# A change to a kernel

A Trainium2 kernel in Tile for eight cores. Each change is traced through the code before it is run; then its result is given, and at the end why.

## The inputs

From the reference program:

~~~python
D_MODEL = 2048
BATCH = 1
SEQ = 256
DEPTH = 1
MIX_WIDTH = D_MODEL
ATTN_WIDTH = MIX_WIDTH // 2
SSM_WIDTH = MIX_WIDTH - ATTN_WIDTH
HEAD_DIM = 64
N_Q_HEADS = ATTN_WIDTH // HEAD_DIM
KV_RATIO = 8
N_KV_HEADS = N_Q_HEADS // KV_RATIO
KV_DIM = N_KV_HEADS * HEAD_DIM
WINDOW = 128
SSM_GROUP = 16
N_SSM_GROUPS = SSM_WIDTH // SSM_GROUP
STATE = 64
IN_COLS = ATTN_WIDTH + 2 * KV_DIM + SSM_WIDTH
D_FF = ((8 * D_MODEL // 3 + 255) // 256) * 256
CONV_WIDTH = 3
EPS = 1e-6
NEG = -1e30
kernel_name = "hybrid_swa_s5_convffn_sandwich_adaln"
~~~

The reference program's inputs, by name, type and shape, before any split over the cores:

~~~text
x: bfloat16 [1, 256, 2048]
c: bfloat16 [1, 2048]
w_ada: bfloat16 [1, 2048, 12288]
b_ada: bfloat16 [1, 12288]
g_pre_mix: bfloat16 [1, 2048]
g_post_mix: bfloat16 [1, 2048]
w_in: bfloat16 [1, 2048, 2304]
attn_sinks: bfloat16 [1, 16]
lam_re: bfloat16 [1, 64, 64]
lam_im: bfloat16 [1, 64, 64]
log_step: bfloat16 [1, 64]
ssm_b_re: bfloat16 [1, 64, 64, 16]
ssm_b_im: bfloat16 [1, 64, 64, 16]
ssm_c_re: bfloat16 [1, 64, 16, 64]
ssm_c_im: bfloat16 [1, 64, 16, 64]
ssm_d: bfloat16 [1, 64, 16]
w_glu: bfloat16 [1, 1024, 1024]
g_attn_out: bfloat16 [1, 1024]
g_ssm_out: bfloat16 [1, 1024]
w_out: bfloat16 [1, 2048, 2048]
g_pre_ffn: bfloat16 [1, 2048]
g_post_ffn: bfloat16 [1, 2048]
w_up: bfloat16 [1, 2048, 11264]
conv_w: bfloat16 [1, 3, 11264]
conv_b: bfloat16 [1, 11264]
w_down: bfloat16 [1, 5632, 2048]
~~~

## The kernel

This version passes the check below. Parts that the changes do not touch are left out, as marked.

~~~python
import math
from concourse import mybir
import concourse.bass as bass
BF = mybir.dt.bfloat16
F32 = mybir.dt.float32
ALU = mybir.AluOpType
ACTF = mybir.ActivationFunctionType
AX = mybir.AxisListType
M8 = ("core_a", "core_b", "hbm")
EPS = 1e-6
MAGIC = 12582912.0
TWO_PI = 6.283185
def input_shard_spec():
    return {
        "attn_sinks": (None, M8),
        "lam_re": (None, M8, None),
        "lam_im": (None, M8, None),
        "log_step": (None, M8),
        "ssm_b_re": (None, M8, None, None),
        "ssm_b_im": (None, M8, None, None),
        "ssm_c_re": (None, M8, None, None),
        "ssm_c_im": (None, M8, None, None),
# ... lines 23 to 27 left out
def kernel(tc, ins, outs):
    nc = tc.nc
    V, A, G, T, SY = nc.vector, nc.scalar, nc.gpsimd, nc.tensor, nc.sync
    pid = SY.partition_id()
    pidv = V.partition_id()
    out = outs[0]
    def dep(inst, on):
        tc.add_manual_dep(
            inst.ins, on.ins.name,
            mybir.DependencyInfo(mybir.DependencyClass.Sync, mybir.DependencyReason.DATA),
            reason="load order",
        )
# ... lines 40 to 42 left out
    ):
        def bank(name, dt=F32, shape=None):
            shape = shape or [128, 512 if dt == F32 else 1024]
            return PS.tile(shape, dt, name=name, tag="b")
        am = P.tile([128, 8, 4], F32, name="am")
        ar = P.tile([128, 8, 6], F32, name="ar")
        ag = P.tile([128, 8, 2], F32, name="ag")
        zg = P.tile([128, 8, 256], BF, name="zg")
        qs = P.tile([128, 8, 4], F32, name="qs")
        rM = [P.tile([128, 8, 256], BF, name=f"rM{i}") for i in range(2)]
        hg = P.tile([128, 8, 2, 256], BF, name="hg")
        yg = [P.tile([p_, 8, 256], BF, name=f"yg{i}") for i, p_ in enumerate((128, 64, 64))]
# ... lines 55 to 58 left out
        ) as cc:
            sem = list(cc.sems)
            def gather(dst, src, i):
                cc.remote_dma_broadcast_einops(dst, src, remote_sem=sem[i], repeat="R p f -> S p R f")
                cc.wait_inc(sem[i], 16, acquire=[dst])
            def scatter(dst, src, i):
                cc.remote_dma_broadcast_einops(dst, src, remote_sem=sem[i], rearrange="R p S f -> S p R f")
                cc.wait_inc(sem[i], 16, acquire=[dst])
            with tc.sbuf_pool(name="early", bufs=1) as E:
                vecs = E.tile([128, 128], BF, name="vecs")
                lam = E.tile([8, 3, 64], BF, name="lam")
                wam = E.tile([128, 16, 512], BF, name="wam")
                x_sb = E.tile([128, 2, 2048], BF, name="x_sb")
                wu_ = E.tile([128, 16, 128], BF, name="wu_")
                wkv = E.tile([128, 16, 256], BF, name="wkv")
                wq = E.tile([128, 16, 128], BF, name="wq")
                hT = E.tile([128, 16, 256], BF, name="hT")
                wout = E.tile([128, 2, 2048], BF, name="wout")
                wglu = E.tile([128, 8, 128], BF, name="wglu")
                war = E.tile([128, 16, 768], BF, name="war")
                xo = E.tile([32, 2048], BF, name="xo")
                cvec = P.tile([88, 2, 64], BF, name="cvec")
                wgf = P.tile([128, 16, 256], BF, name="wgf")
                xr = ins["x"][0].rearrange("(n p) f -> p n f", p=128)
                SY.dma_start(x_sb[:, 0], xr[:, 0])
                A.dma_start(lam[:, 1], ins["lam_im"][0])
                SY.dma_start(lam[:, 0], ins["lam_re"][0])
                A.dma_start(lam[:, 2, 0:1], ins["log_step"][0].rearrange("(g o) -> g o", o=1))
                SY.dma_start(vecs[0:16], ins["c"][0].rearrange("(k p) -> k p", p=128))
                SY.dma_start(x_sb[:, 1], xr[:, 1])
                wadr = ins["w_ada"][0].rearrange("(k p) n -> p k n", p=128)
                for q in range(4):
                    SY.dma_start(wam[:, 4 * q:4 * q + 4], wadr[:, 4 * q:4 * q + 4, bass.ds(pid * 512, 512)])
                badav = E.tile([96, 128], BF, name="badav")
                SY.dma_start(badav[:], ins["b_ada"][0].rearrange("(k p) -> k p", p=128))
                SY.dma_start(vecs[16:32], ins["g_pre_mix"][0].rearrange("(k p) -> k p", p=128))
                dvec = E.tile([128, 1], BF, name="dvec")
                vec2 = E.tile([128, 128], BF, name="vec2")
                sinkb = E.tile([128, 2], BF, name="sinkb")
                win = ins["w_in"][0].rearrange("(k p) n -> p k n", p=128)
                wu_ld = []
                for q in range(4):
                    wu_ld.append(SY.dma_start(wu_[:, 4 * q:4 * q + 4], win[:, 4 * q:4 * q + 4, bass.ds(pid * 128 + 1280, 128)]))
                ident = P.tile([128, 128], BF, name="ident")
                G.memset(ident[:], 1.0)
                G.affine_select(ident[:], ident[:], pattern=[[-1, 128]], compare_op=ALU.is_equal, fill=0.0, base=0, channel_multiplier=1)
                braw = E.tile([128, 2, 4, 16], BF, name="braw")
                G.dma_start(braw[:, 0], ins["ssm_b_re"][0].rearrange("(gp g2) p h -> (g2 p) gp h", g2=2))
                G.dma_start(braw[:, 1], ins["ssm_b_im"][0].rearrange("(gp g2) p h -> (g2 p) gp h", g2=2))
                NB = 64
                iot = E.tile([128, NB], mybir.dt.int32, name="iot")
                G.iota(iot[:], pattern=[[1, NB]], base=0, channel_multiplier=0)
                iotf = E.tile([128, NB], F32, name="iotf")
                G.tensor_copy(iotf[:], iot[:])
                craw = E.tile([128, 2, 2, 64], BF, name="craw")
                for i, nme in enumerate(("ssm_c_re", "ssm_c_im")):
                    G.dma_start(craw[:, i, 0], ins[nme][0].rearrange("g h p -> (g h) p"))
                sel = E.tile([128, 2, 64], BF, name="sel")
                mh = P.tile([128, 1], F32, name="mh")
                V.memset(mh[:], -0.5)
                wz = P.tile([128, 512], BF, name="wz")
                V.memset(wz[:], 0.0)
                epst = P.tile([128, 1], F32, name="epst")
                V.memset(epst[:], EPS)
                dum = P.tile([128, 2], F32, name="dum")
                V.memset(dum[:], 0.5)
                eb = E.tile([128, 2, 4, 4, 2, 16], BF, name="eb")
                V.memset(eb[:], 0.0)
                ce = E.tile([128, 2, 4, 2, 16], BF, name="ce")
                V.memset(ce[:], 0.0)
                for d in range(2):
                    V.tensor_copy(sel[:, d], ident[:, bass.ds((pidv // 4) * 64, 64)])
                identf = E.tile([8, 8], F32, name="identf")
                V.tensor_copy(identf[:], ident[0:8, 0:8])
                ca = E.tile([128, 2, 4, 4, 2, 16], BF, name="ca")
                V.memset(ca[:], 0.0)
                uz = E.tile([128, 4, 4, 64], BF, name="uz")
                V.memset(uz[:], 0.0)
                kt_sb = E.tile([128, 4, 128], BF, name="kt_sb")
                V.memset(kt_sb[:], 0.0)
                on2 = E.tile([128, 2], BF, name="on2")
# ... lines 140 to 142 left out
                on1 = E.tile([128, 1], BF, name="on1")
                V.memset(on1[:], 1.0 / 1024)
                mask = E.tile([128, 3, 128], BF, name="mask")
                V.memset(mask[:], 0.0)
                ones = E.tile([128, 128], BF, name="ones")
                V.memset(ones[:], 1.0)
                o2048 = P.tile([128, 128], BF, name="o2048")
                V.memset(o2048[:], 1.0 / 2048)
                def table(fn):
                    A.activation(dum[:, 1:2], dum[:, 0:1], fn)
                def warm(n):
                    wps_ = bank("warm")
                    for _ in range(n):
                        T.matmul(wps_[:], lhsT=ident[:], rhs=wz[:], start=True, stop=True)
                table(ACTF.Tanh)
                dt = E.tile([8, 1], F32, name="dt")
                A.activation(dt[:], lam[:, 2, 0:1], ACTF.Exp)
                lf = E.tile([8, 4, 2, 64], F32, name="lf")
# ... lines 161 to 168 left out
                lt = E.tile([128, 4, 4], F32, name="lt")
# ... lines 170 to 172 left out
                vps = bank("vps", BF)
                T.transpose(vps[:, 0:16], vecs[0:16, :], ident[0:16, 0:16])
                warm(6)
                cT = E.tile([128, 16], F32, name="cT")
                V.tensor_copy(cT[:], vps[:, 0:16])
                fr = E.tile([128, 4, 4], F32, name="fr")
# ... lines 179 to 183 left out
                NA = 20 + 4 * NB
                ang = E.tile([128, 2, NA], F32, name="ang")
                rnd = E.tile([128, 2, NA], F32, name="rnd")
                pw = E.tile([128, 4, 5], F32, name="pw")
                p4 = E.tile([128, 4], F32, name="p4")
                p4r = E.tile([128, 4], F32, name="p4r")
                ssq = E.tile([128, 2], F32, name="ssq")
                xrs = E.tile([128, 2], F32, name="xrs")
                mg = E.tile([128, 4, 5], F32, name="mg")
                cth = E.tile([128, 16], F32, name="cth")
                cact = P.tile([128, 16], BF, name="cact")
# ... lines 195 to 217 left out
                bl = E.tile([128, 2, 4, 16], F32, name="bl")
                blt = E.tile([128, 2, 2, 4, 16], F32, name="blt")
# ... lines 220 to 222 left out
                G.tensor_tensor(bl[:, 1], blt[:, 0, 1], blt[:, 1, 0], ALU.subtract)
                G.dma_start(dvec[:], ins["ssm_d"][0].rearrange("g (h o) -> (g h) o", o=1))
                G.dma_start(vec2[0:1], ins["g_attn_out"][:, :])
                G.dma_start(vec2[1:2], ins["g_ssm_out"][:, :])
                dec = E.tile([128, 2, 4, 64], F32, name="dec")
                for i in range(2):
                    G.tensor_copy(dec[:, i], mg[:, :, 4:5].broadcast_to([128, 4, 64]))
                G.memset(dec[:, :, :, 0:1], 0.0)
                xp = E.tile([128, 2, 4, 64], BF, name="xp")
                G.memset(xp[:, :, :, 0:1], 0.0)
                sc = E.tile([128, 2, NA], F32, name="sc")
                pam = bank("pam")
                def ada_mix(k0, k1):
                    for k in range(k0, k1):
                        for m in range(4):
                            T.matmul(pam[:, m:m + 1], lhsT=wam[:, k, 128 * m:128 * m + 128], rhs=cact[:, k:k + 1], start=(k == 0 and m == 0), stop=(k == 15), skip_group_check=True)
                def x_tr(n, q):
                    tp = bank("tp", BF, [128, 8, 128])
                    for k in range(8):
                        T.transpose(tp[:, k], x_sb[:, n, 128 * (8 * q + k):128 * (8 * q + k) + 128], ident[:])
                    dst = hT[:, 8 * q:8 * q + 8, 128 * n:128 * n + 128]
                    if (n, q) == (1, 0):
                        V.tensor_copy(dst, tp[:])
                    else:
                        A.copy(dst, tp[:])
                warm(1)
                x_tr(0, 0)
# ... lines 250 to 252 left out
                ak = E.tile([128, 2, 4, 5], F32, name="ak")
                V.tensor_tensor(ak[:, 0], mg[:], sc5[:, 1], ALU.mult)
                V.tensor_tensor(ak[:, 1], mg[:], sc5[:, 0], ALU.mult)
                gk = E.tile([128, 2, 4, 4], F32, name="gk")
                V.tensor_tensor(gk[:], ak[:, :, :, 1:5], ak[:, :, :, 0:4], ALU.subtract)
                tb = E.tile([128, 4, 4, 4, 16], F32, name="tb")
                S4 = [128, 4, 4, 16]
                def bk(ap):
                    return ap.rearrange("p g k -> p k g").unsqueeze(3).broadcast_to(S4)
                def bb(i):
                    return bl[:, i].unsqueeze(1).broadcast_to(S4)
# ... lines 264 to 274 left out
                s4 = E.tile([128, 4], F32, name="s4")
                A.copy(s4[:], pam[:, 0:4])
                gather(am[:], s4[:], 0)
                for d in range(2):
                    s = slice(64 * d, 64 * d + 64)
                    e = G if d else V
                    V.tensor_tensor(eb[s, 0, :, :, d], tb[s, 0], tb[s, 1], ALU.subtract)
                    e.tensor_tensor(eb[s, 1, :, :, d], tb[s, 2], tb[s, 3], ALU.add)
                dep(wu_ld[2], tb_i)
                A.copy(craw[:, :, 1], craw[:, :, 0])
                vps2 = bank("vps2", BF)
                T.transpose(vps2[:, 0:96], badav[:], ident[0:96, 0:96])
                T.transpose(vps2[:, 96:128], vecs[0:32, :], ident[0:32, 0:32])
                badaT = P.tile([128, 96], F32, name="badaT")
                gT = P.tile([128, 128], F32, name="gT")
                A.copy(badaT[:], vps2[:, 0:96])
                A.copy(gT[:, 0:32], vps2[:, 96:128])
                g_pre, g_post, g_pre2, g_post2 = (gT[:, 16 + 16 * i:32 + 16 * i] for i in range(4))
                for i in (0, 2):
# ... lines 294 to 297 left out
                for i in range(2):
                    T.transpose(cps[:, 128 * i:128 * i + 128], craw[:, i].rearrange("p d s -> p (d s)"), ident[:])
                warm(2)
                cst = E.tile([128, 2, 4, 16], BF, name="cst")
                for d in range(2):
                    s = slice(64 * d, 64 * d + 64)
                    src = cps[s, 0:256].rearrange("p (i gp g2 h) -> p i gp g2 h", i=2, gp=4, g2=2)[:, :, :, d]
                    A.copy(cst[s], src)
                    A.copy(ce[s, 0, :, d], src[:, 0])
                    A.mul(ce[s, 1, :, d], src[:, 1], -1.0)
                SY.dma_start(wkv[:], win[:, :, 1024:1280])
                SY.dma_start(wq[:], win[:, :, bass.ds(pid * 128, 128)])
                for i, nme in enumerate(("g_post_mix", "g_pre_ffn", "g_post_ffn")):
                    SY.dma_start(vec2[32 + 16 * i:48 + 16 * i], ins[nme][0].rearrange("(k p) -> k p", p=128))
                SY.dma_start(wglu[:], ins["w_glu"][0].rearrange("(k p) n -> p k n", p=128))
                SY.dma_start(sinkb[:], ins["attn_sinks"][0:1, :].broadcast_to([128, 2]))
                wo = ins["w_out"][0]
                SY.dma_start(wout[:, 0], wo[bass.ds(pid * 128, 128), :])
                war_ld = []
                def ld_war(q):
                    war_ld.append(SY.dma_start(war[:, q], wadr[:, q, bass.ds(pid * 768 + 4096, 768)]))
                for q in range(4):
                    ld_war(q)
                wout1_ld = SY.dma_start(wout[:, 1], wo[bass.ds(pid * 128 + 1024, 128), :])
                SY.dma_start(xo[:], ins["x"][0][bass.ds(pid * 32, 32), :])
                for q in range(4, 16):
                    ld_war(q)
                amv = E.tile([128, 32], F32, name="amv")
                V.tensor_tensor(amv[:], am[:].rearrange("p r f -> p (r f)"), badaT[:, 0:32], ALU.add)
                a1 = E.tile([128, 16], F32, name="a1")
                V.scalar_tensor_tensor(a1[:], amv[:, 16:32], 1.0, g_pre, ALU.add, ALU.mult)
                for k in range(16):
                    e = (0, 1, 0, 2, 0, 1, 0, 2, 0, 1, 0, 2, 0, 1, 0, 0)[k]
                    if e == 1:
                        A.activation(hT[:, k], hT[:, k], ACTF.Identity, bias=amv[:, k:k + 1], scale=a1[:, k:k + 1])
                    else:
                        (G if e else V).tensor_scalar(hT[:, k], hT[:, k], a1[:, k:k + 1], amv[:, k:k + 1], ALU.mult, ALU.add)
                wps = [bank(f"wps{i}", BF, [128, 4, 128]) for i in range(2)]
                wb = E.tile([128, 2, 4, 128], BF, name="wb")
                for i in range(2):
                    for k in range(4):
                        T.transpose(wps[i][:, k], eb[:, i, k].rearrange("p g d h -> p (g d h)"), ident[:])
                pu = bank("pu", F32, [128, 256])
                for k in range(16):
                    T.matmul(pu[:], lhsT=wu_[:, k], rhs=hT[:, k], start=(k == 0), stop=(k == 15))
                A.copy(wb[:, 0], wps[0][:])
                V.tensor_copy(wb[:, 1], wps[1][:])
                kt_ps = bank("kt_ps", F32, [128, 4, 128])
# ... lines 346 to 348 left out
                rc = E.tile([128, 256], BF, name="rc")
                G.tensor_copy(rc[:], sc[:, 1, 20:])
                tcx = E.tile([128, 4, 4, 4, 16], F32, name="tcx")
                def ba(i):
                    return ak[:, i, :, 1:5].rearrange("p g k -> p k g").unsqueeze(3).broadcast_to(S4)
                def bc(i):
                    return cst[:, i].unsqueeze(1).broadcast_to(S4)
# ... lines 356 to 359 left out
                for d in range(2):
                    s = slice(64 * d, 64 * d + 64)
                    G.tensor_tensor(ca[s, 0, :, :, d], tcx[s, 0], tcx[s, 1], ALU.subtract)
                    G.tensor_tensor(tcx[s, 3], tcx[s, 3], tcx[s, 2], ALU.add)
                    G.tensor_scalar(ca[s, 1, :, :, d], tcx[s, 3], -1.0, None, ALU.mult)
                u = E.tile([128, 4, 64], BF, name="u")
                A.copy(u[:], pu[:].rearrange("p (c j) -> p j c", j=4))
                for gp in range(4):
                    sl = slice(32 * gp, 32 * gp + 32)
                    (A.copy if gp == 3 else V.tensor_copy)(uz[sl, gp], u[sl])
                rs_ = E.tile([128, 2, 256], BF, name="rs_")
                A.copy(rs_[:, 0], sc[:, 0, 20:])
                A.mul(rs_[:, 1], sc[:, 0, 20:], -1.0)
                dvf = E.tile([128, 1], F32, name="dvf")
                V.tensor_copy(dvf[:], dvec[:])
                dgD = E.tile([128, 128], BF, name="dgD")
                V.tensor_scalar(dgD[:], ident[:], dvf[:, 0:1], None, ALU.mult)
                pw_ = [bank(f"pw{i}", F32, [128, 4, 64]) for i in range(2)]
                for i in range(2):
                    for j in range(4):
                        T.matmul(pw_[i][:], lhsT=wb[:, i, 3 - j], rhs=uz[:, :, j], start=(j == 0), stop=(j == 3))
                pwb = E.tile([128, 2, 256], BF, name="pwb")
                for i in range(2):
                    A.copy(pwb[:, i], pw_[i][:].rearrange("p g c -> p (g c)"))
                for gp in range(4):
                    sl = slice(32 * gp, 32 * gp + 32)
                    A.copy(kt_sb[sl, :, sl], kt_ps[sl, :, sl])
                table(ACTF.Gelu_apprx_tanh)
                pk = bank("pk", F32, [128, 256])
                for k in range(16):
                    T.matmul(pk[:], lhsT=wkv[:, k, 0:128], rhs=hT[:, k], start=(k == 0), stop=(k == 15))
                kb = E.tile([128, 256], BF, name="kb")
                A.copy(kb[:], pk[:])
                kT = E.tile([128, 256], BF, name="kT")
                pq = bank("pq", F32, [128, 256])
                for k in range(16):
                    T.matmul(pq[:], lhsT=wq[:, k], rhs=hT[:, k], start=(k == 0), stop=(k == 15))
                    if k == 7:
                        pk2 = bank("pk2", F32, [128, 256])
                        T.matmul(pk2[:], lhsT=sel[:].rearrange("p d c -> p (d c)"), rhs=kb[:], start=True, stop=True)
                        A.copy(kT[:], pk2[:])
                        vps3 = bank("vps3", BF)
                        T.transpose(vps3[:, 0:80], vec2[0:80, :], ident[0:80, 0:80])
                        A.copy(gT[:, 32:80], vps3[:, 32:80])
                        A.copy(gT[:, 80:82], vps3[:, 0:2])
                qT = E.tile([128, 256], BF, name="qT")
                A.mul(qT[:], pq[:], 0.125)
                t1 = E.tile([128, 2, 256], BF, name="t1")
                t2 = E.tile([128, 2, 256], BF, name="t2")
# ... lines 409 to 413 left out
                wr = E.tile([128, 512], BF, name="wr")
                V.tensor_tensor(wr[:], t1[:].rearrange("p i n -> p (i n)"), t2[:].rearrange("p i n -> p (i n)"), ALU.add)
                xs = E.tile([128, 2, 256], BF, name="xs")
                V.tensor_tensor_scan(xs[:].rearrange("p i n -> p (i n)"), dec[:].rearrange("p i g c -> p (i g c)"), wr[:], 0.0, ALU.mult, ALU.add)
                t3 = E.tile([128, 2, 4, 64], BF, name="t3")
                t4 = E.tile([128, 2, 4, 64], BF, name="t4")
# ... lines 420 to 428 left out
                for gp in range(4):
                    s = slice(32 * gp, 32 * gp + 32)
                    for j in range(4):
                        for i in range(2):
                            T.matmul(py[s, j], lhsT=ca[:, i, j, gp].rearrange("p d h -> p (d h)"), rhs=xp[:, i, gp], start=False, stop=(i == 1), skip_group_check=True, tile_position=(0, 32 * gp))
                z = E.tile([128, 256], BF, name="z")
# ... lines 435 to 438 left out
                sinkf = E.tile([128, 2], F32, name="sinkf")
                mx = E.tile([128, 2, 2], F32, name="mx")
                ngm = E.tile([128, 2, 2], F32, name="ngm")
                rsum = E.tile([128, 2, 2], F32, name="rsum")
                es = E.tile([128, 2, 2], F32, name="es")
                rinv = E.tile([128, 2, 2], F32, name="rinv")
                attn = E.tile([128, 256], BF, name="attn")
                pss = []
                for hh in range(2):
                    b = slice(64 * hh, 64 * hh + 64)
                    ps = bank(f"pss{hh}")
                    pss.append(ps)
                    T.matmul(ps[:, 0:384], lhsT=ident[:], rhs=mask[:].rearrange("p a b -> p (a b)"), start=True, stop=False, skip_group_check=True)
                    T.matmul(ps[:, 0:128], lhsT=qT[b, 0:128], rhs=kT[b, 0:128], start=False, stop=True, skip_group_check=True)
                    T.matmul(ps[:, 128:384], lhsT=qT[b, 128:256], rhs=kT[b, 0:256], start=False, stop=True, skip_group_check=True)
# ... lines 454 to 456 left out
                pr = E.tile([128, 2, 384], BF, name="pr")
                for hh in range(2):
# ... lines 459 to 461 left out
                    V.tensor_scalar(ngm[:, hh], mx[:, hh], -1.0, None, ALU.mult)
                    for n, (c0, c1) in enumerate(cuts):
                        A.activation(pr[:, hh, c0:c1], pss[hh][:, c0:c1], ACTF.Exp, bias=ngm[:, hh, n:n + 1], accum_out=rsum[:, hh, n:n + 1])
                V.tensor_tensor(es[:], sb2, mx[:], ALU.subtract)
                A.activation(es[:], es[:], ACTF.Exp)
                zh = E.tile([128, 256], BF, name="zh")
# ... lines 468 to 472 left out
                vv = E.tile([128, 2, 2, 64], BF, name="vv")
                for d in range(2):
                    V.tensor_copy(vv[:, :, d], pv[:, :, bass.ds((pidv // 4) * 64, 64)])
                pT = E.tile([128, 2, 3, 128], BF, name="pT")
                def p_tr(hh):
                    tp = bank("tpp", BF, [128, 3, 128])
                    for q in range(3):
                        T.transpose(tp[:, q], pr[:, hh, 128 * q:128 * q + 128], ident[:])
                    V.tensor_copy(pT[:, hh], tp[:])
                p_tr(0)
# ... lines 483 to 486 left out
                gth = E.tile([128, 256], BF, name="gth")
                A.activation(gth[:], pg[:], ACTF.Tanh, scale=0.5)
                rinv2 = E.tile([128, 2, 2], F32, name="rinv2")
# ... lines 490 to 492 left out
                dgr = E.tile([128, 2, 2, 64], F32, name="dgr")
                G.tensor_copy(dgr[:], rinv[:].rearrange("p h n -> p n h").unsqueeze(3).broadcast_to([128, 2, 2, 64]))
                ssm = E.tile([128, 256], BF, name="ssm")
                sqs = [E.tile([128, 256], BF, name=f"sq{i}") for i in range(2)]
                for hh in range(2):
                    b = slice(64 * hh, 64 * hh + 64)
                    po = bank("po", F32, [128, 256])
                    T.matmul(po[:, 0:128], lhsT=vv[:, 0].rearrange("p d c -> p (d c)"), rhs=pT[:, hh, 0], start=True, stop=True)
                    T.matmul(po[:, 128:256], lhsT=vv[:, 0].rearrange("p d c -> p (d c)"), rhs=pT[:, hh, 1], start=True, stop=False)
                    T.matmul(po[:, 128:256], lhsT=vv[:, 1].rearrange("p d c -> p (d c)"), rhs=pT[:, hh, 2], start=False, stop=True)
                    if hh:
                        A.copy(attn[b], po[b])
                    else:
                        V.tensor_copy(attn[b], po[b])
                V.scalar_tensor_tensor(ssm[:], gth[:], 1.0, zh[:], ALU.add, ALU.mult)
# ... lines 508 to 516 left out
                st = E.tile([128, 4], F32, name="stk")
                sth = E.tile([128, 2, 2], F32, name="sth")
# ... lines 519 to 526 left out
                def ada_rest(k0, k1):
                    for k in range(k0, k1):
                        for m in range(6):
                            T.matmul(par[:, m:m + 1], lhsT=war[:, k, 128 * m:128 * m + 128], rhs=cact[:, k:k + 1], start=(k == 0 and m == 0), stop=(k == 15), skip_group_check=True)
                xops = bank("xops", BF, [128, 16, 32])
                for kt in range(16):
                    T.transpose(xops[:, kt], xo[:, 128 * kt:128 * kt + 128], ident[0:32, 0:32])
                xoT = P.tile([128, 2, 256], BF, name="xoT")
                ada_rest(0, 2)
                warm(6)
                rr = E.tile([128, 4], F32, name="rr")
# ... lines 538 to 540 left out
                dg = E.tile([128, 4, 128], BF, name="dg")
# ... lines 542 to 546 left out
                for n in range(4):
                    T.matmul(pbs[n // 2][:, 128 * (n % 2):128 * (n % 2) + 128], lhsT=dg[:, n], rhs=ident[:], start=True, stop=True)
                def hv(ap, h):
                    return ap.rearrange("p (s h t) -> p s h t", h=2, t=16)[:, :, h]
                sas = [E.tile([128, 2, 128], BF, name=f"sa{i}") for i in range(2)]
                for h in range(2):
                    for i, act in enumerate(acts):
                        V.tensor_tensor(sas[i][:, h].rearrange("p (s t) -> p s t", t=16), hv(pbs[i][:], h), hv(act[:], h), ALU.mult)
                A.copy(xoT[:].rearrange("p h (k t) -> p k h t", t=16), xops[:].rearrange("p k (h t) -> p k h t", h=2))
                xsq = E.tile([128, 16, 32], BF, name="xsq")
                A.activation(xsq[:].rearrange("p k t -> p (k t)"), xops[:].rearrange("p k t -> p (k t)"), ACTF.Square)
                ssn, atn = sas
                mS = [E.tile([128, 8, 256], BF, name=f"mS{i}") for i in range(2)]
                groups = ((0, 4), (4, 8), (8, 12), (12, 14), (14, 16))
                def proj(h, gi):
                    k0, k1 = groups[gi]
                    pm = bank("pm", F32, [128, k1 - k0, 128])
                    for kt in range(k0, k1):
                        T.matmul(pm[:, kt - k0], lhsT=wout[:, 1, 128 * kt:128 * kt + 128], rhs=ssn[:, h], start=(kt == k0), stop=False, skip_group_check=True)
                        T.matmul(pm[:, kt - k0], lhsT=wout[:, 0, 128 * kt:128 * kt + 128], rhs=atn[:, h], start=False, stop=True, skip_group_check=True)
                    return pm
                def proj_out(h, gi, pm, e):
                    k0, k1 = groups[gi]
                    dv = mS[h][:].rearrange("p s (k t) -> p k s t", t=16)
                    src = pm[:].rearrange("p k (s t) -> p k s t", t=16)
                    return A.copy(dv[:, k0:k1], src) if e else V.tensor_copy(dv[:, k0:k1], src)
                for gi in range(5):
                    proj_out(0, gi, proj(0, gi), (0, 1, 0, 1, 1)[gi])
                scatter(rM[0][:], mS[0][:], 2)
                ada_rest(2, 16)
                s8 = E.tile([128, 6], F32, name="s8")
                s8_i = A.copy(s8[:], par[:, 0:6])
                gather(ar[:], s8[:], 4)
                pxq = bank("pxq")
                for kt in range(16):
                    T.matmul(pxq[:, 0:32], lhsT=o2048[:], rhs=xsq[:, kt], start=(kt == 0), stop=(kt == 15))
                sxq = P.tile([128, 32], F32, name="sxq")
                V.tensor_scalar(sxq[:], pxq[:, 0:32], EPS, None, ALU.add)
                def bt(t):
                    return t[:].unsqueeze(1).broadcast_to([128, 16, 16])
                def k3(ap):
                    return ap.rearrange("p (k t) -> p k t", t=16)
                a6 = P.tile([128, 48], F32, name="a6")
                V.tensor_tensor(a6[:].rearrange("p (r f) -> p r f", f=6), ar[:], badaT[:, 32:80].rearrange("p (r f) -> p r f", f=6), ALU.add)
                c1 = P.tile([128, 16, 16], BF, name="c1")
                c2 = P.tile([128, 16, 16], BF, name="c2")
                c3 = P.tile([128, 16, 16], BF, name="c3")
                c4 = P.tile([128, 2, 16, 8], BF, name="c4")
                def ex(ap):
                    return ap.unsqueeze(2).broadcast_to([128, 16, 16])
                cs = P.tile([128, 3, 16], F32, name="cs")
# ... lines 598 to 601 left out
                xc2 = P.tile([128, 2, 256], BF, name="xc2")
# ... lines 603 to 606 left out
                tts = [P.tile([128, 256], BF, name=f"tt{h}") for h in range(2)]
                s3s = [P.tile([128, 16, 3, 16], BF, name=f"s3{h}") for h in range(2)]
                tcs = [P.tile([128, 256], BF, name=f"tc2{h}") for h in range(2)]
                has = [P.tile([128, 256], BF, name=f"ha{h}") for h in range(2)]
                hos = [P.tile([128, 256], BF, name=f"ho{h}") for h in range(2)]
                rqs = [P.tile([128, 16], F32, name=f"rq{h}") for h in range(2)]
                n1s = [P.tile([128, 16], F32, name=f"n1{h}") for h in range(2)]
                n2s = [P.tile([128, 16], F32, name=f"n2{h}") for h in range(2)]
                r1s = [P.tile([128, 16], BF, name=f"r1{h}") for h in range(2)]
                r2s = [P.tile([128, 16], BF, name=f"r2{h}") for h in range(2)]
                psts = {}
                def mix_in(h):
                    tt, s3, tc2 = tts[h], s3s[h], tcs[h]
                    ps = bank("psm", F32, [128, 256])
                    for r in range(8):
                        T.matmul(ps[:], lhsT=ident[:], rhs=rM[h][:, r], start=(r == 0), stop=(r == 7))
                    V.tensor_tensor(tt[:], ps[:], c1f, ALU.mult)
                    A.activation(s3[:, :, 0], k3(ps[:]), ACTF.Square)
                    V.tensor_tensor(s3[:, :, 1], k3(tt[:]), k3(xoT[:, h]), ALU.mult)
                    V.tensor_tensor(s3[:, :, 2], k3(tt[:]), k3(tt[:]), ALU.mult)
                    V.tensor_tensor(tc2[:], tt[:], c2f, ALU.mult)
                def mix_st(h):
                    pst = psts[h] = bank("pst")
                    for kt in range(16):
                        T.matmul(pst[:, 0:48], lhsT=o2048[:], rhs=s3s[h][:, kt].rearrange("p a t -> p (a t)"), start=(kt == 0), stop=(kt == 15))
                def mix_r1(h):
                    A.activation(rqs[h][:], psts[h][:, 0:16], ACTF.Sqrt, bias=epst[:, 0:1])
                    with nc.allow_low_precision(reason="the scale multiplies bf16 values"):
                        V.reciprocal(r1s[h][:], rqs[h][:])
                def mix_r2(h):
                    pst, r1, n1, n2, ha = psts[h], r1s[h], n1s[h], n2s[h], has[h]
                    V.tensor_tensor(n1[:], pst[:, 32:48], r1[:], ALU.mult)
                    G.tensor_tensor(k3(ha[:]), k3(tcs[h][:]), bt(r1), ALU.mult)
                    V.scalar_tensor_tensor(n2[:], pst[:, 16:32], 2.0, n1[:], ALU.mult, ALU.add)
                    G.tensor_tensor(ha[:], ha[:], xc2[:, h], ALU.add)
                    V.tensor_tensor(n2[:], n2[:], r1[:], ALU.mult)
                    V.tensor_tensor(n2[:], n2[:], sxq[:, 16 * h:16 * h + 16], ALU.add)
                    V.tensor_scalar(n2[:], n2[:], EPS, None, ALU.max)
                    V.reciprocal(n2[:], n2[:])
                    A.activation(r2s[h][:], n2[:], ACTF.Sqrt)
                def mix_h(h):
                    V.tensor_tensor(k3(hos[h][:]), k3(has[h][:]), bt(r2s[h]), ALU.mult)
                    ho_i = V.tensor_tensor(hos[h][:], hos[h][:], c3f, ALU.add)
                    gather(hg[:, :, h], hos[h][:], (5, 8)[h])
                    return ho_i
                warm(1)
                mix_in(0)
                g0 = proj(1, 0)
                proj_out(1, 0, g0, 1)
                g1 = proj(1, 1)
                mix_st(0)
                proj_out(1, 1, g1, 0)
                mix_r1(0)
                g2 = proj(1, 2)
                g3 = proj(1, 3)
                g4 = proj(1, 4)
                proj_out(1, 2, g2, 1)
                proj_out(1, 3, g3, 1)
                proj_out(1, 4, g4, 1)
                mix_r2(0)
                scatter(rM[1][:], mS[1][:], 3)
                ho0_i = mix_h(0)
                warm(8)
                mix_in(1)
            with tc.sbuf_pool(name="late", bufs=1, reuse_waits="tile") as L:
                wur = ins["w_up"][0].rearrange("(k p) n -> p k n", p=128)
                wup, wup_ld = {}, {}
                cuts = ((1, 0, 320), (0, 0, 256), (1, 320, 704), (0, 256, 704))
                for i, (vg, e0, e1) in enumerate(cuts):
                    wup[i] = L.tile([128, 16, e1 - e0], BF, name=f"wup{i}")
                    for h in range(4):
                        k4 = slice(4 * h, 4 * h + 4)
                        wup_ld[i, h] = SY.dma_start(wup[i][:, k4], wur[:, k4, bass.ds(pid * 704 + 5632 * vg + e0, e1 - e0)])
                dep(wup_ld[0, 1], s8_i)
                dep(wup_ld[1, 1], ho0_i)
                def up_cols(m):
                    if m == 5:
                        return ((3, 640 - 256, 64), (0, 0, 64))
                    vg, c = (0, 128 * m) if m < 5 else (1, 128 * m - 704)
                    for i, (v, e0, e1) in enumerate(cuts):
                        if v == vg and e0 <= c and c + 128 <= e1:
                            return ((i, c - e0, 128),)
                cw, cb = ins["conv_w"][0], ins["conv_b"][0]
                for vg in range(2):
                    c0 = pid * 704 + 5632 * vg
                    SY.dma_start(cvec[44 * vg:44 * vg + 33, 0], cw[:, bass.ds(c0, 704)].rearrange("k (r p) -> k r p", p=64))
                    SY.dma_start(cvec[44 * vg + 33:44 * vg + 44, 0], cb[bass.ds(c0, 704)].rearrange("(r p) -> r p", p=64))
                wdn = L.tile([128, 6, 2048], BF, name="wdn")
                wdr = ins["w_down"][0]
                for q in (1, 2, 3, 4):
                    SY.dma_start(wdn[:, q], wdr[bass.ds(pid * 704 + 128 * q, 128), :])
                SY.dma_start(wgf[:], wadr[:, :, bass.ds(pid * 256 + 10240, 256)])
                SY.dma_start(wdn[0:64, 5], wdr[bass.ds(pid * 704 + 640, 64), :])
                SY.dma_start(wdn[:, 0], wdr[bass.ds(pid * 704, 128), :])
                ff = L.tile([128, 6, 256], BF, name="ff")
                V.memset(ff[64:128, 5], 0.0)
                cv = {}
                gl = {}
                pfs = {}
                def up_mm(m, h, ks=range(16)):
                    if m not in pfs:
                        pfs[m] = bank("pf", F32, [128, 8, 2, 16])
                    o = 0
                    for c_, c, w in up_cols(m):
                        for k in ks:
                            lhsT = wup[c_][:, k, c:c + w]
                            if h is None:
                                T.matmul(pfs[m][o:o + w], lhsT=lhsT, rhs=hg[:, :, :, 16 * k:16 * k + 16], start=(k == 0), stop=(k == 15), skip_group_check=True)
                            else:
                                T.matmul(pfs[m][o:o + w, :, h], lhsT=lhsT, rhs=hg[:, :, h, 16 * k:16 * k + 16], start=(k == 0 and h == 0), stop=(k == 15), skip_group_check=True)
                        o += w
                def up_conv(m, after):
                    ps = pfs[m][:].rearrange("p s h t -> p (s h t)")
                    t = L.tile([128, 256], BF, name=f"cv{m}")
                    A.activation(t[:], ps, ACTF.Identity, bias=cvT[:, 3, m:m + 1], scale=cvT[:, 2, m:m + 1])
                    for f, *args in after:
                        if f is gate_half:
                            f(*args)
                    V.scalar_tensor_tensor(t[:, 1:256], ps[:, 0:255], cvT[:, 1, m:m + 1], t[:, 1:256], ALU.mult, ALU.add)
                    V.scalar_tensor_tensor(t[:, 2:256], ps[:, 0:254], cvT[:, 0, m:m + 1], t[:, 2:256], ALU.mult, ALU.add)
                    cv[m] = t
                    for f, *args in after:
                        if f is prod:
                            f(*args)
                def up_tile(m, after=()):
                    if m in pfs:
                        if m > 7:
                            up_mm(m, 0, range(8, 16))
                        up_mm(m, 1)
                    else:
                        up_mm(m, None)
                    up_conv(m, after)
                def gate_half(i, lo):
                    m = 5 + i if not lo else 6 + i
                    src = slice(64, 128) if not lo else slice(0, 64)
                    dst = slice(0, 64) if not lo else slice(64, 128)
                    if i not in gl:
                        gl[i] = L.tile([128, 256], BF, name=f"gl{i}")
                    A.activation(gl[i][dst], cv[m][src], ACTF.Gelu_apprx_tanh)
                def prod(i):
                    n = 128 if i < 5 else 64
                    V.tensor_tensor(ff[0:n, i], gl[i][0:n], cv[i][0:n], ALU.mult)
                up_mm(6, 0, range(8))
                mix_st(1)
                mix_r1(1)
                mix_r2(1)
                ho1_i = mix_h(1)
                table(ACTF.Gelu_apprx_tanh)
                dep(wup_ld[2, 2], ho1_i)
                x1 = [L.tile([128, 2, 16, 8], BF, name=f"x1{h}") for h in range(2)]
                for h in range(2):
                    G.tensor_tensor(k3(tts[h][:]), k3(tts[h][:]), bt(r1s[h]), ALU.mult)
                    G.tensor_tensor(x1[h][:].rearrange("p b t a -> p a b t"), tts[h][:].rearrange("p (a b t) -> p a b t", b=2, t=16), xoT[:, h].rearrange("p (a b t) -> p a b t", b=2, t=16), ALU.add)
                G.tensor_copy(cvec[:, 1], cvec[:, 0])
                G.memset(wdn[64:128, 5], 0.0)
                blk = L.tile([128, 128], F32, name="blk")
                b3 = blk[:].rearrange("p (t a) -> p t a", a=8)
                G.memset(blk[:], 1.0)
                G.affine_select(b3, b3, pattern=[[-8, 16], [0, 8]], compare_op=ALU.is_ge, fill=0.0, base=0, channel_multiplier=1)
                G.affine_select(b3, b3, pattern=[[8, 16], [0, 8]], compare_op=ALU.is_ge, fill=0.0, base=7, channel_multiplier=-1)
                up_mm(6, 0, range(8, 16))
                up_mm(7, 0)
                for k0 in (0, 8):
                    for m in (0, 1):
                        up_mm(m, 0, range(k0, k0 + 8))
                for m in (8, 9, 10):
                    up_mm(m, 0, range(8))
                vps4 = bank("vps4", BF)
                T.transpose(vps4[:, 80:168], cvec[:].rearrange("r d p -> r (d p)"), ident[0:88, 0:88])
                cvT = P.tile([128, 4, 11], F32, name="cvT")
                for vg in range(2):
                    for d in range(2):
                        s = slice(64 * d, 64 * d + 64)
                        r0 = d if vg == 0 else 1 - d
                        m0, n = (11 * vg + r0) // 2, (11 - r0 + 1) // 2
                        A.copy(cvT[s, :, m0:m0 + n], vps4[s, 80 + 44 * vg:124 + 44 * vg].rearrange("p (q r) -> p q r", q=4)[:, :, r0:11:2])
                up_tile(6)
                g6 = ((gate_half, 0, True), (gate_half, 1, False))
                up_tile(7, g6)
                up_tile(0, ((gate_half, 1, True), (gate_half, 2, False)))
                up_tile(1)
                prod(1)
                up_tile(8)
                for m in (9, 10):
                    up_tile(m, ((gate_half, m - 7, True), (gate_half, m - 6, False)))
                up_tile(2, ((gate_half, 4, True), (gate_half, 5, False)))
                prod(2)
                for m in (3, 4):
                    up_tile(m)
                    prod(m)
                up_tile(5)
                gate_half(0, False)
                prod(0)
                prod(5)
                pieces = ((0, 16), (16, 24), (24, 32))
                sF = [L.tile([128, 8, 16 * (t1 - t0)], BF, name=f"sF{i}") for i, (t0, t1) in enumerate(pieces)]
                rF = (rM[0][:], rM[1][:, :, 0:128], rM[1][:, :, 128:256])
                pds = {}
                def down(i, b, a0, a1, ks, first, last, e):
                    t0, t1 = pieces[i]
                    n = t1 - t0
                    key = (i, b, a0)
                    if first:
                        pds[key] = bank("pd", F32, [128, a1 - a0, 8 * n])
                    ps = pds[key]
                    for a in range(a0, a1):
                        kt = 2 * a + b
                        for k in ks:
                            rhs = ff[:, k].rearrange("p (s t) -> p s t", t=32)[:, :, t0:t1]
                            T.matmul(ps[:, a - a0], lhsT=wdn[:, k, 128 * kt:128 * kt + 128], rhs=rhs, start=(first and a == a0 and k == ks[0]), stop=(last and k == ks[-1]), skip_group_check=True)
                    if last:
                        src = ps[:].rearrange("p a (s t) -> p a s t", t=n)
                        dst = sF[i][:].rearrange("p s (b t a) -> p b a s t", b=2, a=8)[:, b, a0:a1]
                        if e:
                            A.copy(dst, src)
                        else:
                            V.tensor_copy(dst, src)
                ov = out[0].rearrange("(r t) (a f) -> (t a) r f", t=32, a=8)
                tails = {}
                def tail_sum(i):
                    n = pieces[i][1] - pieces[i][0]
                    if i:
                        psf = bank("psf", F32, [128, 2, n, 8])
                        for r in range(8):
                            T.matmul(psf[:].rearrange("p b t a -> p (b t a)"), lhsT=ident[:], rhs=rF[i][:, r], start=(r == 0), stop=(r == 7))
                    else:
                        q4 = L.tile([128, 4, 256], BF, name="q4")
                        psf = L.tile([128, 2, n, 8], BF, name="q1")
# ... lines 835 to 837 left out
                    fsq = L.tile([128, 2, n, 8], BF, name=f"fsq{i}")
                    fc = L.tile([128, 2, n, 8], BF, name=f"fc{i}")
# ... lines 840 to 842 left out
                x1T = [L.tile([8 * (t1 - t0), 256], BF, name=f"x1T{i}") for i, (t0, t1) in enumerate(pieces)]
                def x1_tr(i, e):
                    t0, t1 = pieces[i]
                    n = t1 - t0
                    xps = bank("xps", BF, [8 * n, 2, 128])
                    for b in range(2):
                        T.transpose(xps[:, b], x1[t0 // 16][:, b, t0 % 16:t0 % 16 + n].rearrange("p t a -> p (t a)"), ident[:])
                    src = xps[:].rearrange("p b f -> p (b f)")
                    A.copy(x1T[i][:], src) if e else V.tensor_copy(x1T[i][:], src)
                ps3, ypss, srs, yos = {}, {}, {}, {}
                def tail_a(i):
                    n = pieces[i][1] - pieces[i][0]
                    fsq, fc = tails[i]
                    p3 = ps3[i] = bank("p3", F32, [8 * n, 2])
                    for b in range(2):
                        T.matmul(p3[:, 0:1], lhsT=fsq[:, b].rearrange("p t a -> p (t a)"), rhs=o2048[:, 0:1], start=(b == 0), stop=(b == 1), skip_group_check=True)
                    srs[i] = L.tile([8 * n, 1], F32, name=f"sr{i}")
                    V.tensor_copy(srs[i][:], p3[:, 0:1])
                def tail_t(i):
                    n = pieces[i][1] - pieces[i][0]
                    fc = tails[i][1]
                    yps = ypss[i] = bank("yps", BF, [8 * n, 2, 128])
                    for b in range(2):
                        T.transpose(yps[:, b], fc[:, b].rearrange("p t a -> p (t a)"), ident[:])
                def tail_b(i):
                    n = pieces[i][1] - pieces[i][0]
                    p3 = ps3[i]
                    T.matmul(p3[:, 1:2], lhsT=blk[0:8 * n, 0:8 * n], rhs=srs[i][:], start=False, stop=True, skip_group_check=True)
                    tail_t(i)
                    r3 = L.tile([8 * n, 1], F32, name=f"r3{i}")
                    A.activation(r3[:], p3[:, 1:2], ACTF.Sqrt, bias=epst[0:8 * n, 0:1])
                    V.reciprocal(r3[:], r3[:])
                    yo = yos[i] = L.tile([8 * n, 256], BF, name=f"yo{i}")
                    V.scalar_tensor_tensor(yo[:], ypss[i][:].rearrange("p b f -> p (b f)"), r3[:, 0:1], x1T[i][:], ALU.mult, ALU.add)
                def tail_g(i):
                    gather(yg[i][:], yos[i][:], (7, 10, 14)[i])
                def tail_out(i, e):
                    t0, t1 = pieces[i]
                    e.dma_start(ov[8 * t0:8 * t1], yg[i][:])
# ... lines 882 to 896 left out
                s2 = L.tile([128, 2], F32, name="s2")
                A.copy(s2[:], pag[:, 0:2])
                gather(ag[:], s2[:], 12)
                a2 = L.tile([128, 16], F32, name="a2")
# ... lines 901 to 918 left out
                tail_g(0)
                tail_out(0, SY)
                down(2, 1, 0, 4, every, True, True, 0)
                down(2, 1, 4, 6, every, True, True, 1)
# ... lines 923 to 927 left out
                tail_g(1)
                tail_out(1, SY)
                tail_sum(2)
                tail_a(2)
# ... lines 932 to 935 left out
~~~

## The check

Each version is built for the chip and then run in the instruction-level simulator with its race detector on. The run must end, and the outputs must be finite and agree with the reference within bounds. A version can fail by a data race, a semaphore race, a deadlock, NaN or inf, wrong values, a read of memory that it has not written, or a refusal by the build. The simulator fills memory that was never written with NaN and refuses most reads of bytes that still belong to an earlier tile. Tile gives a tile its slot at its first write; tiles of one tag take their slots in the order in which the code first writes them, while other ready work may be reordered; a deadlock over slots is found when the kernel is built. The race detector takes semaphore waits and drains, with what follows from them, as order. Queue order serves between TensorE's matmuls and transposes, except in the row-tile case below; on another engine it does not order a compute instruction's write after an earlier compute instruction's read, whatever the distance. It also counts as data races, when nothing orders them, two engines on one PSUM bank and 32-partition quadrant, reads included; two matmuls from different row tiles of one tiling mode into one bank and quadrant; and two Pool instructions in which different Q7 cores both read or both write the same 16 partitions, the cores being counted from each operand's start partition. A wait on an engine's compute instruction covers its earlier compute instructions. Most reads of SBUF or PSUM bytes last written under another tensor's name are refused, padding included.

## Change 1, to the kernel above

~~~diff
--- before.py
+++ after.py
@@ -671,12 +671,20 @@
             with tc.sbuf_pool(name="late", bufs=1, reuse_waits="tile") as L:
                 wur = ins["w_up"][0].rearrange("(k p) n -> p k n", p=128)
                 wup, wup_ld = {}, {}
+                def ld_cvec():
+                    cw, cb = ins["conv_w"][0], ins["conv_b"][0]
+                    for vg in range(2):
+                        c0 = pid * 704 + 5632 * vg
+                        SY.dma_start(cvec[44 * vg:44 * vg + 33, 0], cw[:, bass.ds(c0, 704)].rearrange("k (r p) -> k r p", p=64))
+                        SY.dma_start(cvec[44 * vg + 33:44 * vg + 44, 0], cb[bass.ds(c0, 704)].rearrange("(r p) -> r p", p=64))
                 cuts = ((1, 0, 320), (0, 0, 256), (1, 320, 704), (0, 256, 704))
                 for i, (vg, e0, e1) in enumerate(cuts):
                     wup[i] = L.tile([128, 16, e1 - e0], BF, name=f"wup{i}")
                     for h in range(4):
                         k4 = slice(4 * h, 4 * h + 4)
                         wup_ld[i, h] = SY.dma_start(wup[i][:, k4], wur[:, k4, bass.ds(pid * 704 + 5632 * vg + e0, e1 - e0)])
+                        if (i, h) == (0, 0):
+                            ld_cvec()
                 dep(wup_ld[0, 1], s8_i)
                 dep(wup_ld[1, 1], ho0_i)
                 def up_cols(m):
@@ -686,11 +694,6 @@
                     for i, (v, e0, e1) in enumerate(cuts):
                         if v == vg and e0 <= c and c + 128 <= e1:
                             return ((i, c - e0, 128),)
-                cw, cb = ins["conv_w"][0], ins["conv_b"][0]
-                for vg in range(2):
-                    c0 = pid * 704 + 5632 * vg
-                    SY.dma_start(cvec[44 * vg:44 * vg + 33, 0], cw[:, bass.ds(c0, 704)].rearrange("k (r p) -> k r p", p=64))
-                    SY.dma_start(cvec[44 * vg + 33:44 * vg + 44, 0], cb[bass.ds(c0, 704)].rearrange("(r p) -> r p", p=64))
                 wdn = L.tile([128, 6, 2048], BF, name="wdn")
                 wdr = ins["w_down"][0]
                 for q in (1, 2, 3, 4):
@@ -746,6 +749,16 @@
                 def prod(i):
                     n = 128 if i < 5 else 64
                     V.tensor_tensor(ff[0:n, i], gl[i][0:n], cv[i][0:n], ALU.mult)
+                G.tensor_copy(cvec[:, 1], cvec[:, 0])
+                vps4 = bank("vps4", BF)
+                T.transpose(vps4[:, 80:168], cvec[:].rearrange("r d p -> r (d p)"), ident[0:88, 0:88])
+                cvT = P.tile([128, 4, 11], F32, name="cvT")
+                for vg in range(2):
+                    for d in range(2):
+                        s = slice(64 * d, 64 * d + 64)
+                        r0 = d if vg == 0 else 1 - d
+                        m0, n = (11 * vg + r0) // 2, (11 - r0 + 1) // 2
+                        A.copy(cvT[s, :, m0:m0 + n], vps4[s, 80 + 44 * vg:124 + 44 * vg].rearrange("p (q r) -> p q r", q=4)[:, :, r0:11:2])
                 up_mm(6, 0, range(8))
                 mix_st(1)
                 mix_r1(1)
@@ -757,7 +770,6 @@
                 for h in range(2):
                     G.tensor_tensor(k3(tts[h][:]), k3(tts[h][:]), bt(r1s[h]), ALU.mult)
                     G.tensor_tensor(x1[h][:].rearrange("p b t a -> p a b t"), tts[h][:].rearrange("p (a b t) -> p a b t", b=2, t=16), xoT[:, h].rearrange("p (a b t) -> p a b t", b=2, t=16), ALU.add)
-                G.tensor_copy(cvec[:, 1], cvec[:, 0])
                 G.memset(wdn[64:128, 5], 0.0)
                 blk = L.tile([128, 128], F32, name="blk")
                 b3 = blk[:].rearrange("p (t a) -> p t a", a=8)
@@ -771,15 +783,6 @@
                         up_mm(m, 0, range(k0, k0 + 8))
                 for m in (8, 9, 10):
                     up_mm(m, 0, range(8))
-                vps4 = bank("vps4", BF)
-                T.transpose(vps4[:, 80:168], cvec[:].rearrange("r d p -> r (d p)"), ident[0:88, 0:88])
-                cvT = P.tile([128, 4, 11], F32, name="cvT")
-                for vg in range(2):
-                    for d in range(2):
-                        s = slice(64 * d, 64 * d + 64)
-                        r0 = d if vg == 0 else 1 - d
-                        m0, n = (11 * vg + r0) // 2, (11 - r0 + 1) // 2
-                        A.copy(cvT[s, :, m0:m0 + n], vps4[s, 80 + 44 * vg:124 + 44 * vg].rearrange("p (q r) -> p q r", q=4)[:, :, r0:11:2])
                 up_tile(6)
                 g6 = ((gate_half, 0, True), (gate_half, 1, False))
                 up_tile(7, g6)
~~~

### Trace

1. The hunks, in the diff's order.
 a. A function `ld_cvec` now holds the four `cvec` loads. It touches `cvec` [88, 2, 64], plane 0, and the SY queue.
 b. `ld_cvec()` is called once, when `(i, h) == (0, 0)`, between `wup_ld[0, 0]` and `wup_ld[0, 1]`.
 c. The old `cw, cb` lines and their loop, which stood after all sixteen `wup` loads, go.
 d. `G.tensor_copy(cvec[:, 1], cvec[:, 0])`, the `vps4` bank (tag "b"), its transpose, the tile `cvT` [128, 4, 11] and four `A.copy` now come before `up_mm(6, 0, range(8))`.
 e. The old copy between the `x1` loop and `G.memset(wdn[64:128, 5], 0.0)` goes.
 f. The old `vps4`/`cvT` block before `up_tile(6)` goes.

2. Names in hunk a. Does the loop `for vg in range(2)` inside `ld_cvec` disturb the surrounding `for i, (vg, e0, e1) in enumerate(cuts)`? It is in a function, so `vg`, `c0`, `cw` and `cb` are local to it. The call happens after `wup_ld[0, 0]` has been formed with `vg=1`, and the next trip h=1 still uses `vg=1`, so the column is `pid*704 + 5632 + 0`. `pid`, `SY`, `ins` and `cvec` are defined far above. No later printed line uses `cw` or `cb`. The outer scope is undisturbed.

3. Coverage of `cvec`. For vg=0, rows 0..32 come from `conv_w` (3 × 11 = 33 rows of 64) and rows 33..43 from `conv_b`. For vg=1, rows 44..76 and 77..87. Together rows 0..87 of plane 0 are written, which is the whole partition extent. `G.tensor_copy(cvec[:, 1], cvec[:, 0])` fills plane 1. The transpose reads [88, 128] = both planes. Nothing unwritten is read. Which bytes are these? `cvec = P.tile(...)` belongs to P, not to E, so the early load does not land on bytes that an E tile still owns.

4. Does an order exist among load, copy, transpose and `cvT`? The load writes `cvec[:, 0]`, the Pool copy reads it and writes `cvec[:, 1]`, TensorE reads both, and ScalarE reads `vps4`. All are tile accesses in code order: load (hunk b), then copy, transpose and copies (hunk d). Tile therefore puts semaphores on each edge. The Trainium skill states that only the full 16 on a DMA's semaphore means its data has landed, and four separate loads are four producers of the Pool copy; each is a tracked write of `cvec`. The copy was written after the loads before, and still is.

5. SY queue. New order: `wup_ld[0,0]`, four `cvec` loads, `wup_ld[0,1]` (waits on `s8_i`), ..., `wup_ld[1,1]` (waits on `ho0_i`), ..., `wup_ld[2,2]` (waits on `ho1_i`). Can a cycle form now that `vps4` stands ahead of `ho1_i`? The chain is: `ho1_i` needs `mix_st(1)`; `pst` takes a tag "b" slot after `vps4`; `vps4` needs the `cvec` loads. Those loads precede `wup_ld[2,2]` on SY, so they do not wait for `ho1_i`. Moving only hunk d, with the loads left in place behind `wup_ld[2,2]`, would have closed such a ring; hunk b removes it. The ring is open.

6. The remaining predecessor of the loads among the late loads is `wup_ld[0,0]`. Its tile is in "late" and waits for whichever "early" tiles lay there. Do those tiles have a reader that comes after `vps4`? The E block ends with `mix_in(1)`, and all E readers are written there or earlier (`proj(1, gi)`, `proj_out`, `scatter(rM[1][:], mS[1][:], 3)`). None depends on `vps4`, `cvT` or `cvec`. On TensorE, the last of them (`proj(1, 4)`, tag "b" banks) come ahead of `vps4` in bank order. The wait resolves whatever the addresses. `wup_ld[0,0]` itself has no `dep`.

7. PSUM slots. The number of "b" buffers is in lines left out, but the order can be compared. Old first writes after `psm` of h=1: pf6, pst, pf7, pf0, pf1, pf8, pf9, pf10, vps4. At the old `vps4`, seven `pf` banks were open and held until their `up_conv`, so `vps4` made eight. New order: vps4, pf6, pst, pf7, pf0, pf1, pf8, pf9, pf10. `vps4` is freed by four ScalarE copies that need nothing from any `pf`, and `pst` is freed by `mix_r1(1)`/`mix_r2(1)`. At pf10 the seven `pf` banks are open and the earlier two may be freed. The peak demand at the end is seven, not eight; pressure falls. While `vps4` waits, what must be free? The banks ahead (`warm`, `psm`) are released by V and A operations of `mix_in(1)`, which come earlier. No slot waits on a later instruction.

8. ScalarE queue: `A.copy(cvT...)` now precedes `mix_r1(1)`'s Sqrt. The copies wait on the transpose, which waits on Pool and SY as in steps 5 and 6; none of these waits on `mix_r1(1)`. The same holds on TensorE, where `mix_st(1)` follows the transpose, and on Pool, where the copy precedes `mix_r2(1)`'s two adds: Pool stalls until `cvec` lands, and `cvec` needs nothing from Pool's later work. Only time is at stake.

9. Remote side. Could a peer core be starved? `scatter` 3 is issued before `mix_in(1)`, ahead of the new block, and the `hg` gather for h=1 comes after it on every core alike. Each core's block depends only on its own loads, so every core reaches `mix_h(1)`.

10. Operands of the moved block. `vps4[:, 80:168]` is 88 bf16 columns starting at byte 160, 4-byte aligned, even count: pairs fill whole words, as the Trainium skill's PSUM page requires for a 2-byte transpose. `cvT` copies, vg=0: d=0 gives r0=0, m0=0, n=6; d=1 gives r0=1, m0=0, n=5 (r = 1,3,..,9). vg=1: d=0 gives r0=1, m0=(11+1)//2=6, n=5; d=1 gives r0=0, m0=5, n=6. Partitions 0..63 get m 0..5 and 6..10; partitions 64..127 get 0..4 and 5..10. All 11 columns are written on both halves. Source columns 80..123 and 124..167 lie in the transposed range. Values are those of the same expressions as before.

11. Does the transposed bank disturb an accumulation? A transpose clears the bits of its own bank only, and two live tiles never share one. pf6 starts with `start=(k == 0 and h == 0)` in its own bank. When a later `pf` reuses `vps4`'s bank, its slot waits for the ScalarE reads, and its first matmul starts a new group, so no old bits are added to and no ScalarE read meets a TensorE write.

12. Pool neighbours. At the new place the copy spans partitions 0..87 from start 0, the same core mapping as the adds of `mix_r2`, and touches `cvec` alone. At the old place, the `x1` add and `G.memset(wdn[64:128, 5], 0.0)` become neighbours. The memset starts at partition 64, so its cores differ from the add's, and both write partitions 64..127: the two need an order between them, even though the add touches `x1`, `tts`, `xoT`, and the memset touches `wdn`, with no shared bytes. The removed copy carried a wait on the `cvec` loads; did another instruction lean on it? The memset has its own slot wait, and its SY companion writes rows 0..63, so nothing did.

13. Rebinding. Hunk d sets `s`, `d`, `n`, `vg`, `r0`, `m0`, `cvT` earlier. `prod`, `up_tile`, `down` set their own `n`; `up_conv` reads `cvT` only when called from `up_tile(6)` onward. `P.tile` for `cvT` adds no bytes to the kernel.

14. Weighing. The riskiest new access is the transpose of `cvec` ahead of `mix_st(1)` and `ho1_i`, since `wup_ld[2,2]` waits on `ho1_i`; it is closed by `if (i, h) == (0, 0): ld_cvec()`, which puts the loads ahead of every SY load with a manual dependency. What stays uncertain is the builder's handling of the late pool's reuse and the left-out pool sizes. The forecast is that the version passes.

Verdict before the run: it passes the check (chance of passing: 91 in 100).

### Result

The version passed the check.

## Why change 1 passed

A near version read memory that it had not written, or went out of bounds:

~~~text
concourse.bass_interp.WorkerFailure: Worker process crashed during simulation: 1 (exit code 1), 2 (exit code 1), 3 (exit code 1), 4 (exit code 1), 5 (exit code 1), 6 (exit code 1), 7 (exit code 1), 8 (exit code 1)
Worker 1 raised RuntimeError: Attempt to read data for sbuf tensor cvec_135 (id: 29) accessed memory that's uninitialized
(The other workers' errors are in this exception's `raised`, and on stderr.)
~~~

From that version to this one:

~~~diff
--- before.py
+++ after.py
@@ -667,15 +667,5 @@
                 scatter(rM[1][:], mS[1][:], 3)
                 ho0_i = mix_h(0)
-                G.tensor_copy(cvec[:, 1], cvec[:, 0])
                 warm(8)
-                vps4 = bank("vps4", BF)
-                T.transpose(vps4[:, 80:168], cvec[:].rearrange("r d p -> r (d p)"), ident[0:88, 0:88])
-                cvT = P.tile([128, 4, 11], F32, name="cvT")
-                for vg in range(2):
-                    for d in range(2):
-                        s = slice(64 * d, 64 * d + 64)
-                        r0 = d if vg == 0 else 1 - d
-                        m0, n = (11 * vg + r0) // 2, (11 - r0 + 1) // 2
-                        A.copy(cvT[s, :, m0:m0 + n], vps4[s, 80 + 44 * vg:124 + 44 * vg].rearrange("p (q r) -> p q r", q=4)[:, :, r0:11:2])
                 mix_in(1)
             with tc.sbuf_pool(name="late", bufs=1, reuse_waits="tile") as L:
@@ -760,4 +750,14 @@
                     n = 128 if i < 5 else 64
                     V.tensor_tensor(ff[0:n, i], gl[i][0:n], cv[i][0:n], ALU.mult)
+                G.tensor_copy(cvec[:, 1], cvec[:, 0])
+                vps4 = bank("vps4", BF)
+                T.transpose(vps4[:, 80:168], cvec[:].rearrange("r d p -> r (d p)"), ident[0:88, 0:88])
+                cvT = P.tile([128, 4, 11], F32, name="cvT")
+                for vg in range(2):
+                    for d in range(2):
+                        s = slice(64 * d, 64 * d + 64)
+                        r0 = d if vg == 0 else 1 - d
+                        m0, n = (11 * vg + r0) // 2, (11 - r0 + 1) // 2
+                        A.copy(cvT[s, :, m0:m0 + n], vps4[s, 80 + 44 * vg:124 + 44 * vg].rearrange("p (q r) -> p q r", q=4)[:, :, r0:11:2])
                 up_mm(6, 0, range(8))
                 mix_st(1)
~~~

The place most likely to break was the early read of `cvec`. `G.tensor_copy(cvec[:, 1], cvec[:, 0])` and the transpose now stand ahead of `up_mm(6, 0, range(8))`, so every write of `cvec[:, 0]` must stand earlier still in the code. Tile builds its dependencies from the accesses in the order in which the code writes them.

The four loads do: `ld_cvec()` is called under `if (i, h) == (0, 0):`, inside the "late" pool and before the copy, and they fill rows 0..87 of plane 0.

In the near version the copy stood just after `ho0_i = mix_h(0)`, in front of `with tc.sbuf_pool(name="late", ...)`, while the loads come only inside that pool. No earlier printed line writes `cvec`, so there was no write to wait for. The message names exactly this tensor: "sbuf tensor cvec_135 ... accessed memory that's uninitialized". The two versions differ only in where the copy and the `vps4`/`cvT` block stand. The rule comes from the code order and the message.

The second risk was a ring through `dep(wup_ld[2, 2], ho1_i)`. The loads follow only `wup_ld[0, 0]` of the late loads, which has no `dep`, so `vps4` does not depend on `ho1_i`.

On a chip. No chip run of this version is shown, and a pass in the simulator leaves that open.

The trace in hindsight. The forecast was right. Step 4 decided it (loads before copy in code order), with step 3 for coverage and step 5 for the ring.

Recounted, step 7's two lists and its counts of seven and eight banks hold. Its sentence that V and A operations of `mix_in(1)` release the `warm` bank is false: only matmuls touch that bank, and only `psm` has V and A readers.

Step 5 says that moving only hunk d "would have closed such a ring". That holds if SY issues its loads in the order written, which no printed line shows.

Step 8 speaks of `mix_r2(1)`'s two Pool adds, and step 12 of its adds; one of the two is a multiply. Step 13 says that `up_tile` sets its own `n`; it neither sets nor uses one. Step 14 says that the loads stand ahead of every SY load with a manual dependency; that holds only for the late loads, since `dep(wu_ld[2], tb_i)` holds an earlier one. None of these slips changes the forecast.

Step 7 argued without the left-out number of "b" buffers; the pass settles that no slot cycle forms, since a deadlock over slots is found when the kernel is built.

To carry over. When a consumer block is moved earlier in a Tile kernel, check that every load of its tile is also written earlier in the code, and that those loads do not queue behind one held by a manual dependency on the consumer's followers.
